# A change to a kernel

A Trainium2 kernel in raw Bass. Each change is traced through the code before it is run; then its result is given, and at the end why.

## The inputs

From the reference program:

~~~python
D_MODEL = 1024
BATCH = 1
SEQ = 256
DEPTH = 1
N_META = 16
EPS = 1e-6
SB_HEADS = 8
SB_HEAD_DIM = D_MODEL // 16
SB_WIDTH = SB_HEADS * SB_HEAD_DIM
SB_BLOCK = 128
GLA_HEADS = 4
GLA_DV = D_MODEL // 8
GLA_DK = GLA_DV // 2
GLA_WIDTH = GLA_HEADS * GLA_DV
GLA_KW = GLA_HEADS * GLA_DK
GLA_GATE_RANK = 16
GLA_TAU = 16.0
GLA_CHUNK = 64
MIX_WIDTH = SB_WIDTH + GLA_WIDTH
IN_SPLITS = [SB_WIDTH, SB_WIDTH, SB_WIDTH, GLA_KW, GLA_KW, GLA_WIDTH, GLA_WIDTH, GLA_GATE_RANK]
IN_COLS = sum(IN_SPLITS)
PEER_HEADS = 8
PEER_NKEYS = 128
PEER_TOPK = 16
PEER_QDIM = 128
PEER_HALF = PEER_QDIM // 2
N_EXPERTS = PEER_NKEYS * PEER_NKEYS
PEER_BLOCK = 256
N_HEADS = 8
HEAD_DIM = 128
ATTN_WIDTH = N_HEADS * HEAD_DIM
N_IDX_HEADS = 8
IDX_DIM = 64
TOPK_MAX = 256
CONV_WIDTH = D_MODEL
CONV_K = 3
D_FF = ((8 * D_MODEL // 3 + 255) // 256) * 256
Q_BLOCK = 128
IDX_SCALE = (N_IDX_HEADS ** -0.5) * (IDX_DIM ** -0.5)
PROJ_WIDTH = int(sum(_PROJ_SIZES))
_drawn_inputs = setup_inputs
def setup_inputs(seed=0):
    out = dict(first_inputs(seed))
    for name, value in second_inputs(seed + 1).items():
        if name != "x":
            out[name + "_2"] = value
    return out
def setup_inputs(seed=0):
    import zlib
    import numpy as np
    out = dict(_drawn_inputs(seed))
    spreads = {}
    factors = {'norm_ffn_g_2': 4.068, 'norm_final_g_2': 2.824}
    for name, (base, spread) in spreads.items():
        noise = np.random.default_rng([zlib.crc32(name.encode()), seed]).standard_normal(out[name].shape)
        drawn = base * np.exp(spread * noise) if base else spread * noise
        out[name] = __import__('jax').numpy.asarray(drawn.astype(out[name].dtype))
    for name, factor in factors.items():
        out[name] = (out[name] * factor).astype(out[name].dtype)
    return out
~~~

## The kernel

This version passes the check below. Parts that the changes do not touch are left out, as marked.

~~~python
import math
from contextlib import ExitStack
import numpy as np
import concourse.bass as bass
from concourse import mybir
F32 = mybir.dt.float32
F32R = mybir.dt.float32r
BF16 = mybir.dt.bfloat16
U32 = mybir.dt.uint32
ALU = mybir.AluOpType
ACT = mybir.ActivationFunctionType
AX = mybir.AxisListType
P = 128
D = 1024
C = D // P
META = 16
REAL = 256
T = META + REAL
EPS = 1e-6
SB_HEADS, SB_DIM = 8, 64
GLA_HEADS, GLA_DK, GLA_DV = 4, 64, 128
# ... lines 22 to 26 left out
PH, NKEYS, TOPK = 8, 128, 16
CHAINS = 2 * PH
# ... lines 29 to 43 left out
BLOCK = 1024
RING = 4
# ... lines 46 to 56 left out
FIRST, COUNT, BLOCKS = stages()
SMALL = {}
# ... lines 59 to 62 left out
    SMALL[_name] = (_at, _n)
    _at += _n
SMALL_COLS = _at
KEYS_COLS = PH * NKEYS
KIWI_COLS = C * (2 * IDX_DIM + IDX_HEADS)
TILE0 = {}
# ... lines 69 to 72 left out
    TILE0[_name] = _at
# ... lines 74 to 82 left out
VALUE_AT = [512, 768, 0, 256]
# ... lines 84 to 87 left out
def build(nc, stream, rows_dram, small_dram, keys_dram, kiwi_dram, gain_dram, x_dram, gain_rows_dram, meta_2_dram, out_dram):
    with ExitStack() as ctx:
        def sb(name, shape, dt=F32):
            return ctx.enter_context(nc.sbuf_tensor(name, shape, dt))
        def sem(name):
            return ctx.enter_context(nc.semaphore(name))
        ps = ctx.enter_context(nc.psum_tensor("ps", [P, 8, 512], F32))
        work = sb("work", [P, WORK])
        ring = sb("ring", [P, RING, BLOCK])
        res = sb("res", [P, C, T])
        w_hi = sb("w_hi", [P, RING, BLOCK], F32R)
# ... lines 99 to 102 left out
        peer_root = sb("peer_root", [P, 2])
        small = sb("small", [P, SMALL_COLS])
        ones = sb("ones", [P, P])
        eps = sb("eps", [P, 1])
# ... lines 107 to 115 left out
        var, rstd = spare[:, 0:T], spare[:, T:2 * T]
        def tokens_of(x, n):
            return x[:, 0:C * n].rearrange("p (c t) -> p c t", c=C)
# ... lines 119 to 148 left out
        vtok = one["vtok"].rearrange("p (k n) -> p k n", k=3)
        kbd = one["kbd"].rearrange("p (n t) -> p n t", n=4)
        zm = one["zm"].rearrange("p (h n) -> p h n", h=9)
# ... lines 152 to 174 left out
        sq1 = one["sq"]
# ... lines 176 to 187 left out
        peer_x = (tokens_of(x_peer, REAL), tokens_of(x_lo, REAL))
# ... lines 189 to 216 left out
        landed = [sem(f"landed{i}") for i in range(RING)]
        block_begun, w_hi_ready, w_lo_ready = sem("block_begun"), sem("w_hi_ready"), sem("w_lo_ready")
        x_hi_ready, x_lo_ready = sem("x_hi_ready"), sem("x_lo_ready")
        keys_landed, kiwi_landed = sem("keys_landed"), sem("kiwi_landed")
        x_landed = [sem(f"x_landed{i}") for i in range(4)]
        small_landed, stored = sem("small_landed"), sem("stored")
        zeroed, consts = sem("zeroed"), sem("consts")
        vec_step, act_step, pool_step = sem("vec_step"), sem("act_step"), sem("pool_step")
        tile_ready = sem("tile_ready")
        tile_taken = [sem(f"tile_taken{i}") for i in range(BANKS)]
        squares_ready, folded, sum_ready, root_ready, normed = (
            sem(n) for n in ("squares_ready", "folded", "sum_ready", "root_ready", "normed"))
        glr_ready, glr_taken, gate_logits_ready, gate_biased, gate_soft = (
            sem(n) for n in ("glr_ready", "glr_taken", "gate_logits_ready", "gate_biased",
                             "gate_soft"))
        kbd_ready, z0_ready, z_ready, z_taken, soft_ready, sp_ready, s_ready, d_ready, a_ready = (
            sem(n) for n in ("kbd_ready", "z0_ready", "z_ready", "z_taken", "soft_ready", "sp_ready",
                             "s_ready", "d_ready", "a_ready"))
        vbd_ready, sb_out_ready, sb_mixed, pe_used_sp = (
            sem(n) for n in ("vbd_ready", "sb_out_ready", "sb_mixed", "pe_used_sp"))
        z0_taken, q_zeroed = sem("z0_taken"), sem("q_zeroed")
        k_wide, wide_ready, wide_taken, mix_hi, mix_lo = (
            sem(n) for n in ("k_wide", "wide_ready", "wide_taken", "mix_hi", "mix_lo"))
        head_sq, head_sum, head_logged, head_rooted = (
            sem(n) for n in ("head_sq", "head_sum", "head_logged", "head_rooted"))
        q_exp_in, q_exp, q_decayed, k_exp, k_decayed, k_used = (
            sem(n) for n in ("q_exp_in", "q_exp", "q_decayed", "k_exp", "k_decayed", "k_used"))
        gla_masked, gla_out_ready, silu_ready, gla_mixed = (
            sem(n) for n in ("gla_masked", "gla_out_ready", "silu_ready", "gla_mixed"))
        residual, meta_values_ready = sem("residual"), sem("meta_values_ready")
        key_scores_ready, key_scores_taken, tops_shifted, tops_exp, experts_chosen, gates_ready = (
            sem(n) for n in ("key_scores_ready", "key_scores_taken", "tops_shifted", "tops_exp",
                             "experts_chosen", "gates_ready"))
        row_landed = [sem(f"row_landed{i}") for i in range(ROWS)]
        row_used, dotted, diag_ready, x_turned = (
            sem(n) for n in ("row_used", "dotted", "diag_ready", "x_turned"))
        gains_landed = sem("gains_landed")
        tok_scaled, tok_rooted, tok_kept, tok_normed, tok_turned, kept_turned, tok_squared = (
# ... lines 255 to 262 stand in the diff
        logits_ready, masked_ready, probs_ready, probs_scaled, probs_turned, turned_taken = (
            sem(n) for n in ("logits_ready", "masked_ready", "probs_ready", "probs_scaled",
                             "probs_turned", "turned_taken"))
        attn_ready, attn_taken, conv_ready, sigmoid_ready, conv_gated, mixed_ready = (
            sem(n) for n in ("attn_ready", "attn_taken", "conv_ready", "sigmoid_ready", "conv_gated",
                             "mixed_ready"))
        vis_ready = sem("vis_ready")
        gain_landed, down_ready, final_step, final_rooted, out_ready = (
            sem(n) for n in ("gain_landed", "down_ready", "final_step", "final_rooted", "out_ready"))
# ... lines 272 to 274 left out
        def split_hi(act, b, turn=None):
            if b >= BLOCKS:
                return
            t, k = (0, b % RING) if turn is None else (turn, b % RING)
            act.wait_ge(landed[k], t * 16 + 16 * (b // RING + 1))
            if turn is not None or b >= RING:
                act.wait_ge(block_begun, t * RING + (b - RING + 2))
            nc.scalar.activation(w_hi[:, k, :], ring[:, k, :], ACT.Copy).then_inc(w_hi_ready, 1)
        def split_lo(dve, b, turn=None):
            if b >= BLOCKS:
                return
            t, k = (0, b % RING) if turn is None else (turn, b % RING)
            dve.wait_ge(w_hi_ready, t * RING + (b + 1))
            nc.vector.tensor_tensor(w_lo[:, k, :], ring[:, k, :], w_hi[:, k, :].bitcast(F32),
                                    ALU.subtract).then_inc(w_lo_ready, 1)
        def operand_hi(act, n, src, ready, value, each=1, halves=(0, 1)):
            tokens = src.shape[2]
            for half in halves:
# ... lines 293 to 295 left out
                nc.scalar.activation(x_parts[tokens][0][:, c, :], src[:, c, :], ACT.Copy).then_inc(x_hi_ready, 1)
# ... lines 297 to 309 left out
        def tile_is_taken(eng, g):
            eng.wait_ge(tile_taken[BANK[g]], ORD[g] + 1)
        def tiles_are_taken(eng, g):
            for bank in range(BANKS):
                if BEFORE[g][bank]:
                    eng.wait_ge(tile_taken[bank], BEFORE[g][bank])
# ... lines 316 to 321 left out
        def _(sp):
            for piece in range(4):
                sp.dma_start(res[:, 2 * piece:2 * piece + 2, :].rearrange("p c t -> p (c t)"),
                             x_dram[:, 2 * T * piece:2 * T * (piece + 1)]).then_inc(x_landed[piece], 16)
            sp.dma_start(small[:, :], small_dram).then_inc(small_landed, 16)
# ... lines 327 to 403 left out
        def _(pe):
# ... lines 405 to 411 left out
            def column_block(b, g, tokens, turn=0, tile_turn=None, owed=False, operand=None, skip=0, parts=None, low_first=False):
# ... lines 413 to 420 left out
                for n, (c, part) in enumerate(products):
# ... lines 422 to 426 left out
                    if n == 0 or n == 1 and owed:
                        last.then_inc(block_begun, 1)
                    if low_first and n == C - 1:
                        last.then_inc(mix_lo_read, 1)
                last.then_inc(tile_ready, 1)
            def columns(name, tokens, operand, owed=False):
                b0, g0, n = FIRST[name], TILE0[name], COUNT[name]
# ... lines 434 to 442 left out
            def value_blocks(name, between=None):
# ... lines 444 to 447 left out
                for n in range(COUNT[name] // 2):
# ... lines 449 to 451 left out
                    for j in range(3):
# ... lines 453 to 455 left out
                        for c in range(C):
                            hi = w_hi[:, k:k + 2, c * P:(c + 1) * P]
                            lo = w_lo[:, k:k + 2, c * P:(c + 1) * P]
                            if j == 0:
                                i = mm(out[0:PAIR], x_meta[:, c, :, :], hi, start=c == 0, stop=False)
                                if c == 0:
                                    i.then_inc(block_begun, 1)
                                last = mm(out[0:PAIR], x_meta[:, c, :, :], lo, start=False, stop=c == C - 1)
                                if c == 0 and n:
                                    last.then_inc(block_begun, 1)
# ... lines 466 to 524 left out
            def suffix_sums(h):
                pe.wait_ge(sp_ready, h + 1)
                if h < 8:
# ... lines 528 to 533 left out
                    mm(ps[:, 7, P:2 * P], ones[:, 0:P], s[:, 2 * P:W], start=False, stop=True,
                       skip_group_check=True).then_inc(s_ready, 1)
# ... lines 536 to 542 left out
            def meta_values(half):
# ... lines 544 to 548 left out
                cols = slice(256 * half, 256 * half + 256)
                mm(ps[:, 5, cols], one["rep"][0:PAIR, :], vtok[0:PAIR, 0, cols], start=True,
                   stop=True).then_inc(meta_values_ready, 1)
            def gla_values():
                tiles_are_taken(pe, TILE0["w_in_values"] + 6)
                pe.wait_ge(gla_masked, 4)
                for h in range(GLA_HEADS):
                    o = ps[:, 2 + h // 2, 256 * (h % 2):256 * (h % 2) + 256]
                    cols = slice(512 + GLA_DV * h, 512 + GLA_DV * h + GLA_DV)
                    mm(o, vtok[:, 1, cols], A[:, h, 0:2 * P], start=True, stop=False)
                    mm(o[:, P:2 * P], vtok[:, 2, cols], A[:, h, 2 * P:W], start=False, stop=False)
                    last = mm(o, vtok[0:PAIR, 0, cols], A0[0:PAIR, h, :], start=False, stop=True)
                last.then_inc(gla_out_ready, 1)
            def gla_sums():
                pe.wait_ge(d_ready, 9)
                pe.wait_ge(head_sq, 1)
                for j in range(2):
                    last = mm(ps[:, 6 + j, :], ones[:, 0:P], sqh[:, 512 * j:512 * j + 512], start=True, stop=True)
                last.then_inc(head_sum, 1)
            def sb_values(half):
                if half:
                    tiles_are_taken(pe, TILE0["w_out"])
                else:
                    tiles_are_taken(pe, TILE0["w_in_values"] + 9)
                    pe.wait_ge(a_ready, 9)
                pe.wait_ge(vbd_ready, half + 1)
# ... lines 575 to 581 stand in the diff
            def sb_sums(half):
                pe.wait_ge(head_logged, 1)
                pe.wait_ge(head_sq, half + 2)
                mm(ps[:, 6 + half, :], one["blk64"], sqh[:, 512 * half:512 * half + 512], start=True,
                   stop=True).then_inc(head_sum, 1)
            def mixing(p):
                if p == 0:
                    tiles_are_taken(pe, 12)
# ... lines 590 to 614 left out
            b0, g0 = FIRST["w_out"], TILE0["w_out"]
            mh, ml = x_parts[REAL]
            def mix_pass(k, step):
                pe.wait_ge(mix_hi, step + 1)
                pe.wait_ge(mix_lo, step + 1)
                out, slot = bank_of(g0 + k)[:, 0:REAL], (b0 + k) % RING
                first = None
                for c in ((4, 5, 6, 7), (0, 1), (2, 3))[step]:
# ... lines 623 to 630 stand in the diff
                        first.then_inc(block_begun, 1)
                    last.then_inc(tile_ready, 1)
            for step in range(3):
                for k in range(RING):
                    if step == 0:
                        parts_ready(b0 + k)
                        bank_is_free(pe, g0 + k)
                    mix_pass(k, step)
                    if step == 0 and k == 0:
                        sb_sums(1)
            for k in range(RING, 8):
                column_block(b0 + k, g0 + k, REAL, low_first=k == 7)
            xn2 = tokens_of(sq1, REAL)
            def turn_tokens(t, bank):
                for c in range(C):
                    last = nc.tensor.transpose(ps[:, bank + c // 4, P * (c % 4):P * (c % 4) + P],
                                               xn2[:, c, P * t:P * t + P], ident[:, :])
                last.then_inc(x_turned, 1)
            def key_scores(h):
                tile_is_taken(pe, TILE0["w_peer_q"] + h)
# ... lines 651 to 659 left out
            b0, g0 = FIRST["w_peer_q"], TILE0["w_peer_q"]
            def first_query_block():
                parts_ready(b0)
                bank_is_free(pe, g0)
                out, k = bank_of(g0)[:, 0:REAL], b0 % RING
                for c in range(C - 1):
                    pe.wait_ge(peer_hi, c + 1)
                    i = mm(out, w_hi[:, k, c * P:(c + 1) * P], peer_x[0][:, c, :], start=c == 0, stop=False)
                    if c == 0:
                        i.then_inc(block_begun, 1)
                    mm(out, w_lo[:, k, c * P:(c + 1) * P], peer_x[0][:, c, :], start=False, stop=False)
                for c in range(C - 1):
                    pe.wait_ge(peer_lo, c + 1)
                    mm(out, w_hi[:, k, c * P:(c + 1) * P], peer_x[1][:, c, :], start=False, stop=False)
                c = C - 1
                pe.wait_ge(peer_hi, C)
                mm(out, w_hi[:, k, c * P:(c + 1) * P], peer_x[0][:, c, :], start=False, stop=False)
                mm(out, w_lo[:, k, c * P:(c + 1) * P], peer_x[0][:, c, :], start=False, stop=False)
# ... lines 678 to 709 stand in the diff
                    mm(ps[:, Y_BANK[t] + c // 4, P * (c % 4):P * (c % 4) + P],
                       res[:, c, META + P * t:META + P * t + P], ident[:, :], start=c % 4 == 0, stop=False,
                       skip_group_check=True)
            def add_row(n):
                t, k = n // (SLOTS // 2), n % (SLOTS // 2)
                pe.wait_ge(diag_ready, n + 1)
                for j in range(2):
                    last = mm(ps[:, Y_BANK[t] + j, :], diag[:, n % DIAGS, :],
                              gathered[:, n % ROWS, D + 512 * j:D + 512 * j + 512],
                              start=False, stop=k == SLOTS // 2 - 1, skip_group_check=True)
# ... lines 720 to 738 left out
                                               route["scaled"][:, P * c:P * c + P], ident[:, :])
                last.then_inc(kept_turned, 1)
            pe.wait_ge(key_scores_taken, PH)
            open_rows(0)
            for n in range(SLOTS):
# ... lines 744 to 749 stand in the diff
                elif n == SLOTS // 2 + 20:
                    turn_kept(0)
                elif n == SLOTS // 2 + 26:
                    turn_meta()
            def open_sums(chunks):
                for c in chunks:
                    tile_is_taken(pe, TILE0["w_out_2"] + c)
                    for t in range(2):
                        mm(ps[:, 4 + 2 * t + c // 4, P * (c % 4):P * (c % 4) + P],
                           res[:, c, META + P * t:META + P * t + P], ident[:, :], start=c % 4 == 0, stop=True,
                           skip_group_check=True)
# ... lines 761 to 776 left out
            b0, g0 = FIRST["w_in_2_features"], TILE0["w_in_2_features"]
# ... lines 778 to 829 left out
            def attention_values(n):
# ... lines 831 to 835 left out
                cols = slice(P * h, P * h + P)
# ... lines 837 to 841 left out
            b0, g0 = FIRST["w_in_2_gates"], TILE0["w_in_2_gates"]
# ... lines 843 to 867 left out
            with pe.Fori(0, turns) as i:
                for k in range(RING):
                    first, _ = row_tile(b0 + k, 0, i, HIDDEN0 + k)
                    first.then_inc(block_begun, 1)
# ... lines 872 to 877 left out
        def _(act):
            a = nc.scalar.activation
            steps = [0]
            def link(ins):
                steps[0] += 1
                ins.then_inc(act_step, 1)
                act.wait_ge(act_step, steps[0])
            def square(src, sq, piece):
                c = slice(2 * piece, 2 * piece + 2)
                a(sq[:, c, :], src[:, c, :], ACT.Square).then_inc(squares_ready, 1)
            def root(k):
# ... lines 889 to 892 left out
                a(rstd[:, 0:n], rstd[:, 0:n], ACT.Exp, scale=-0.5).then_inc(root_ready, 1)
            def take(g, out, tokens, turn=0, rows=P):
                act.wait_ge(tile_ready, turn + g + 1)
                a(out, bank_of(g)[0:rows, 0:tokens], ACT.Copy).then_inc(tile_taken[BANK[g]], 1)
            def ahead(b, turn=None):
                split_hi(act, b + LEAD, turn)
# ... lines 899 to 905 left out
            for piece in range(4):
                act.wait_ge(x_landed[piece], 16)
# ... lines 908 to 914 left out
            def gate_softness():
# ... lines 916 to 918 left out
                a(gl, gl, ACT.Ln, bias=1.0).then_inc(gate_soft, 1)
            def decays():
                act.wait_ge(q_exp_in, 1)
                a(dq, dq, ACT.Exp).then_inc(q_exp, 1)
# ... lines 923 to 929 left out
                for j in range(2):
                    i = a(kx[:, j, :], bcum[:, j, META:META + P], ACT.Exp, scale=-1.0,
                          bias=bcum[:, j, META + P - 1:META + P])
                i.then_inc(q_exp, 1)
            def own_decay(n):
# ... lines 935 to 939 left out
                a(ke[:, n % KEY_BUFS, :], bcum[:, j, at:at + P], ACT.Exp, scale=-1.0,
                  bias=bcum[:, j, mid:mid + 1]).then_inc(k_exp, 1)
            def take_wide():
                act.wait_ge(wide_ready, 1)
                for j in range(2):
                    a(A[:, 2 * j:2 * j + 2, P:2 * P].rearrange("p e (i s) -> p e i s", s=SUB),
                      ps[:, 4, REAL * j:REAL * j + REAL].rearrange("p (i e s) -> p e i s", e=2, s=SUB),
                      ACT.Copy).then_inc(wide_taken, 1)
                    a(A0[0:PAIR, 2 * j:2 * j + 2, :].rearrange("p e (i s) -> p e i s", s=SUB),
                      ps[0:PAIR, 6 + j, :].rearrange("p (i e s) -> p e i s", e=2, s=SUB),
                      ACT.Copy).then_inc(wide_taken, 1)
            a(x_meta[:, :, 0, :], tokens_of(sq1, T)[:, :, 0:META], ACT.Copy).then_inc(meta_hi, 1)
            act.wait_ge(glr_ready, 1)
            a(one["glrT"][0:GLA_RANK, :], ps[0:GLA_RANK, 6, 0:T], ACT.Copy).then_inc(glr_taken, 1)
# ... lines 954 to 966 left out
            def softness(n, cols):
# ... lines 968 to 976 left out
                a(s, s, ACT.Ln, bias=1.0).then_inc(soft_ready, 1)
            def weights(n, cols):
                act.wait_ge(d_ready, n + 1)
                a(zm[:, n, 0:cols], zm[:, n, 0:cols], ACT.Exp).then_inc(a_ready, 1)
            def head_squares(part, src, ready, at):
                act.wait_ge(ready, at)
                a(part, src, ACT.Square).then_inc(head_sq, 1)
            def head_root(k, part, src, width):
                act.wait_ge(head_sum, k + 1)
                a(part, src, ACT.Ln, scale=1.0 / width, bias=eps[:, 0:1]).then_inc(head_logged, 1)
                act.wait_ge(head_logged, k + 1)
                a(part, part, ACT.Exp, scale=-0.5).then_inc(head_rooted, 1)
            def two_banks(x):
                return x.rearrange("p (b n) -> p b n", b=2)
            def mixed_hi(c, ready, at):
                act.wait_ge(ready, at)
                a(x_parts[REAL][0][:, c, :], mix[:, c, :], ACT.Copy).then_inc(mix_hi, 1)
            for s in range(16):
# ... lines 995 to 998 left out
                else:
# ... lines 1000 to 1003 left out
                    if n % 2 == 0:
                        cols = VALUE_AT[n // 3]
                        rows = P if n % 3 else PAIR
                        take(TILE0["w_in_values"] + n, vtok[0:rows, n % 3, cols:cols + 2 * COLS], 2 * COLS, rows=rows)
# ... lines 1008 to 1010 left out
                    weights(s - 3, W if s < 11 else REAL)
                if s == 12:
                    head_squares(two_banks(sqh), ps[:, 2:4, :], gla_out_ready, 1)
                    tiles_are_taken(act, 16)
                    a(sil, feat[:, 12:16, META:], ACT.Silu).then_inc(silu_ready, 1)
# ... lines 1016 to 1043 stand in the diff
                  ps[:, 4:6, REAL * (h % 2):REAL * (h % 2) + REAL].rearrange("p x (t k) -> p t x k", t=2),
                  ACT.Copy).then_inc(key_scores_taken, 1)
            def take_query(h):
                take(TILE0["w_peer_q"] + h, qp[:, h, :], REAL)
            def gain_tokens(begin, end):
# ... lines 1049 to 1072 stand in the diff
                g = route["gate"][:, TOPK * c:TOPK * c + TOPK]
# ... lines 1074 to 1079 stand in the diff
                link(a(route["gelu"][:, n:n + 1], route["dot"][:, n:n + 1], ACT.Gelu, scale=peer_root[:, t:t + 1]))
                if n % TOPK == 0:
                    act.wait_ge(gates_ready, n // TOPK + 1)
                link(a(route["coef"][:, n:n + 1], route["gelu"][:, n:n + 1], ACT.Copy,
                       scale=route["gate"][:, n:n + 1]))
                if n >= DIAGS:
                    act.wait_ge(row_used, n - DIAGS + 1)
                a(diag[:, n % DIAGS, :], ident[:, :], ACT.Copy,
                  scale=route["coef"][:, n:n + 1]).then_inc(diag_ready, 1)
            stats = route["stats"].rearrange("p (t k) -> p t k", t=3)
            def token_squares(t):
                act.wait_ge(tok_scaled, t + 1)
                squared = gathered[:, 0, 0:D] if t else route["sc"][:, 2 * NKEYS:2 * NKEYS + D]
                link(a(squared.rearrange("p (b n) -> p b n", b=2), ps[:, (4, 2)[t]:(4, 2)[t] + 2, :],
                       ACT.Square, scale=D ** -0.5, accum_out=stats[:, t, 0:1]))
# ... lines 1095 to 1098 left out
            def second_root(t):
                act.wait_ge(tok_squared, t + 1)
                link(a(stats[:, t, 5:6], stats[:, t, 1:2], ACT.Ln, scale=stats[:, t, 3:4], bias=eps[:, 0:1]))
                a(stats[:, t, 6:7], stats[:, t, 5:6], ACT.Exp, scale=-0.5,
                  bias=stats[:, t, 4:5]).then_inc(tok_rooted, 1)
                a(stats[:, t, 7:8], stats[:, t, 2:3], ACT.Exp, scale=-0.5).then_inc(tok_rooted, 1)
            def meta_root():
# ... lines 1106 to 1108 left out
                link(a(stats[0:META, 2, 2:3], stats[0:META, 2, 0:1], ACT.Ln, bias=eps[0:META, 0:1]))
                a(stats[0:META, 2, 6:7], stats[0:META, 2, 2:3], ACT.Exp, scale=-0.5).then_inc(tok_rooted, 1)
            xn_late = tokens_of(sq_late, T)
# ... lines 1112 to 1116 left out
            def part_hi(at, half, tokens, signal):
                src, c = turned_part(half, tokens)
                act.wait_ge(tok_turned, at)
                a(x_parts[T][0][:, c, tokens], src, ACT.Copy).then_inc(signal, 1)
            def part_copy(half, tokens, signal, at):
                act.wait_ge(signal, at)
# ... lines 1123 to 1130 stand in the diff
                coefficient(n)
                if s == 12 and c + 2 < CHAINS:
                    nc.scalar.preload_act_table_set("natural_log_exp_and_others")
                    top_exp(c + 2)
                    if n == SLOTS // 2 + 12:
# ... lines 1136 to 1149 left out
                elif n == SLOTS // 2 + 31:
                    part_copy(0, slice(0, META), early_lo, 3)
                    act.wait_ge(xn_copied, 3)
                    a(x_meta[:, :, 0, :], xn_late[:, :, 0:META], ACT.Copy).then_inc(meta_hi, 1)
# ... lines 1154 to 1160 left out
            b0, g0 = FIRST["w_in_2_features"], TILE0["w_in_2_features"]
# ... lines 1162 to 1165 left out
            sq = tokens_of(sq_late, T)
# ... lines 1167 to 1173 left out
            a(two["kidup"], ps[:, 4, 0:T], ACT.Copy).then_inc(kiwi_taken, 1)
            a(two["wi"], ps[:, 5, 0:16], ACT.Copy, scale=IDX_SCALE).then_inc(kiwi_taken, 1)
# ... lines 1176 to 1194 left out
            def turned(n):
# ... lines 1196 to 1200 left out
                end = P * (t + 2)
                a(pT[:, n % 2, P:end], ps[:, 5, P:end], ACT.Copy).then_inc(turned_taken, 1)
            def outputs(n):
                t, q = n // 2, n % 2
                act.wait_ge(attn_ready, 4 * (n + 1))
                a(ya[:, 4 * q:4 * q + 4, P * t:P * t + P],
                  ps[:, 6 + n % 2, :].rearrange("p (h m) -> p h m", h=4), ACT.Copy).then_inc(attn_taken, 1)
# ... lines 1208 to 1233 left out
            act.wait_ge(tile_ready, TILE0["w_out_2"])
# ... lines 1235 to 1243 left out
            b0, g0 = FIRST["w_gate_up_2"], TILE0["w_gate_up_2"]
# ... lines 1245 to 1258 left out
            def row_operand(src, b, turn=None):
                ahead(b, turn)
                k = b % RING
                a(x_hi[:, k * REAL:(k + 1) * REAL], src, ACT.Copy).then_inc(x_hi_ready, 1)
# ... lines 1263 to 1270 left out
            for t in range(2):
# ... lines 1272 to 1275 left out
                a(final_rstd[:, t:t + 1], final_sum[:, t:t + 1], ACT.Ln, scale=1.0 / D,
                  bias=eps[:, 0:1]).then_inc(final_step, 1)
                act.wait_ge(final_step, 2 * t + 2)
                a(final_rstd[:, t:t + 1], final_rstd[:, t:t + 1], ACT.Exp, scale=-0.5).then_inc(final_rooted, 1)
        @block.vector
        def _(dve):
            v = nc.vector
            steps = [0]
            def link(ins):
                steps[0] += 1
                ins.then_inc(vec_step, 1)
                dve.wait_ge(vec_step, steps[0])
            tt, ts, stt = v.tensor_tensor, v.tensor_scalar, v.scalar_tensor_tensor
            def fold(k, sq, piece):
                n = T if k == 0 else REAL
                dve.wait_ge(squares_ready, 4 * k + piece + 1)
                if piece:
                    link(tt(sq[:, 0:2, :], sq[:, 0:2, :], sq[:, 2 * piece:2 * piece + 2, :], ALU.add))
                if piece == 3:
                    tt(var[:, 0:n], sq[:, 0, :], sq[:, 1, :], ALU.add).then_inc(folded, 1)
# ... lines 1296 to 1314 left out
            def ahead(b, turn=None):
                split_lo(dve, b + LEAD, turn)
# ... lines 1317 to 1325 left out
            for piece in range(4):
                dve.wait_ge(x_landed[piece], 16)
# ... lines 1328 to 1337 left out
            def gate_bias():
                dve.wait_ge(gate_logits_ready, 1)
                bg = SMALL["b_gate"][0]
                for j in range(2):
                    ts(gx[:, j, :], ps[:, 4 + j, 0:T], small[:, bg + j:bg + j + 1], None,
                       ALU.add).then_inc(gate_biased, 1)
# ... lines 1344 to 1355 left out
            def decayed_queries():
# ... lines 1357 to 1368 left out
                for r in (1, 0):
                    tt(km[:, :, r, :], km[:, :, 0, :], feat[:, 10:12, 0:META], ALU.mult).then_inc(k_wide, 1)
                tt(kx, kx, feat[:, 10:12, META:META + P], ALU.mult).then_inc(k_wide, 1)
# ... lines 1372 to 1379 left out
            def meta_keys():
                tiles_are_taken(dve, 8)
                for h in range(8):
                    rows = slice(64 * (h % 2), 64 * (h % 2) + 64)
                    i = v.tensor_copy(kbd[rows, h // 2, META * h:META * h + META], feat[rows, 4 + h // 2, 0:META])
                    link(i) if h < 7 else i.then_inc(kbd_ready, 1)
            def own_masks():
                dve.wait_ge(consts, CONSTS)
                dve.wait_ge(k_used, 2 * SUBS)
                for j in range(2):
                    for half in range(2):
                        cols = slice(2 * P * half, 2 * P * half + P)
# ... lines 1392 to 1411 left out
            def scaled(n):
                if n < 8:
                    dve.wait_ge(z_ready, n + 1)
                    stt(zm[:, n, :], ps[:, 5, 0:W], SB_DIM ** -0.5, one["hide"], ALU.mult,
                        ALU.add).then_inc(z_taken, 1)
                else:
                    dve.wait_ge(z0_ready, 1)
                    ts(zm[:, n, 0:REAL], ps[:, 4, 0:REAL], SB_DIM ** -0.5, None, ALU.mult).then_inc(z0_taken, 1)
            def softplus(n, cols):
# ... lines 1421 to 1423 left out
                stt(sp_[:, n % 2, 0:cols], zm[:, n, 0:cols], 0.0, soft[:, n % 2, 0:cols], ALU.max,
                    ALU.add).then_inc(sp_ready, 1)
            def log_weight(n, cols):
                dve.wait_ge(s_ready, n + 1)
                bank = 4 if n == 8 else 7
                tt(zm[:, n, 0:cols], zm[:, n, 0:cols], ps[:, bank, 0:cols], ALU.subtract).then_inc(d_ready, 1)
            def meta_value_blocks(half):
                cols = slice(256 * half, 256 * half + 256)
                dve.wait_ge(meta_values_ready, half + 1)
                tt(one["vbd"][:, cols], ps[:, 5, cols], one["bdm"][:, cols], ALU.mult).then_inc(vbd_ready, 1)
# ... lines 1434 to 1441 left out
            def gla_normed():
                dve.wait_ge(head_rooted, 1)
                tt(mix[:, 4:8, :], mix[:, 4:8, :], rh[:, 1, :].rearrange("p (h t) -> p h t", h=4),
                   ALU.mult).then_inc(gla_mixed, 1)
            def sb_normed(half):
                at = SMALL["sb_norm"][0]
                dve.wait_ge(head_rooted, half + 2)
                for c in range(2 * half, 2 * half + 2):
                    i = stt(mix[:, c, :], ps[:, 4 + half, 256 * (c % 2):256 * (c % 2) + 256],
                            small[:, at + c:at + c + 1], rh[:, 0, 256 * c:256 * c + 256], ALU.mult, ALU.mult)
                i.then_inc(sb_mixed, 1)
            def mixed_lo(c, at):
                dve.wait_ge(mix_hi, at)
                tt(x_parts[REAL][1][:, c, :], mix[:, c, :], x_parts[REAL][0][:, c, :].bitcast(F32),
                   ALU.subtract).then_inc(mix_lo, 1)
            for s in range(16):
                if s < 4:
                    ahead(12 + s)
                    if s % 2:
# ... lines 1461 to 1473 stand in the diff
                    softplus(s - 1, W if s < 9 else REAL)
                if s < 8:
# ... lines 1476 to 1493 stand in the diff
                dve.wait_ge(tile_ready, g + 1)
                tt(res[:, n, META:], res[:, n, META:], bank_of(g)[:, 0:REAL], ALU.add).then_inc(
                    tile_taken[BANK[g]], 1)
            gain2 = SMALL["norm2"][0]
            def query_lo(c):
# ... lines 1499 to 1516 stand in the diff
            hi, lo = R["hi"].bitcast(U32), R["lo"].bitcast(U32)
            cand = R["cand"]
            eq1, eq2 = (R[k].rearrange("p (s a) -> p s a", a=TOPK) for k in ("eq1", "eq2"))
            digits = iota[:, 0:TOPK].unsqueeze(1).broadcast_to([P, TOPK, TOPK])
            STEPS = 18
# ... lines 1522 to 1530 left out
            def route_step(c, step):
# ... lines 1532 to 1534 left out
                if step == 0:
                    dve.wait_ge(key_scores_taken, c % PH + 1)
# ... lines 1537 to 1584 left out
                else:
                    stt(expert[:, TOPK * c:TOPK * c + TOPK], R["i1"], float(NKEYS), R["i2"], ALU.mult,
                        ALU.add).then_inc(experts_chosen, 1)
            def gates(c, step):
                g = R["gate"][:, TOPK * c:TOPK * c + TOPK]
                if step == 0:
                    dve.wait_ge(tops_exp, c + 1)
                    mark(v.reciprocal(R["rsum"][:, c:c + 1], R["sum"][:, c:c + 1]))
                else:
                    settled()
                    ts(g, g, R["rsum"][:, c:c + 1], None, ALU.mult).then_inc(gates_ready, 1)
            def dot(n):
# ... lines 1597 to 1600 left out
                if n == 1:
                    dve.wait_ge(key_scores_ready, PH)
                if n >= 2:
                    dve.wait_ge(dotted, n - 1)
                bank = (6, 0)[t]
                v.tensor_tensor_reduce(
                    R["product"][:, D * (n % 2):D * (n % 2) + D], gathered[:, n % ROWS, 0:D],
                    ps[:, bank:bank + 2, :].rearrange("p b n -> p (b n)"), 1.0, 0.0, ALU.mult, ALU.add,
# ... lines 1609 to 1621 stand in the diff
                dve.wait_ge(row_used, SLOTS // 2 * (t + 1))
                dve.wait_ge(gains_landed, 32)
                tt(R["scaled"], ps[:, (4, 2)[t]:(4, 2)[t] + 2, :].rearrange("p b n -> p (b n)"), gain_f,
                   ALU.mult).then_inc(tok_scaled, 1)
            def square_scaled(t):
                dve.wait_ge(tok_scaled, t + 1)
                v.tensor_tensor_reduce(R["normed"], R["scaled"], R["scaled"], 1.0 / D, 0.0, ALU.mult, ALU.add,
                                       stats[:, t, 1:2]).then_inc(tok_squared, 1)
            def norm_tokens(t):
                dve.wait_ge(tok_rooted, (2, 4)[t])
                for half in range(2):
                    cols = slice(512 * half, 512 * half + 512)
                    stt(R["normed"][:, cols], R["scaled"][:, cols], stats[:, t, 6:7], gain_mix[:, cols], ALU.mult,
# ... lines 1635 to 1644 left out
            def part_lo(half, tokens, ready, at, signal):
# ... lines 1646 to 1650 left out
                tt(x_parts[T][1][:, c, tokens], src, x_parts[T][0][:, c, tokens].bitcast(F32),
                   ALU.subtract).then_inc(signal, 1)
            def take_kept(t, half):
                dve.wait_ge(kept_turned, t + 1)
                v.tensor_copy(res[:, 4 * half:4 * half + 4, META + P * t:META + P * t + P],
                              ps[:, 4 + half, :].rearrange("p (c t) -> p c t", c=4)).then_inc(residual, 1)
# ... lines 1657 to 1666 stand in the diff
                    scale_sums(0)
                elif k == 5:
                    square_scaled(0)
                elif k == 16:
                    norm_tokens(0)
# ... lines 1672 to 1692 left out
            b0, g0 = FIRST["w_in_2_features"], TILE0["w_in_2_features"]
# ... lines 1694 to 1736 left out
            for c in range(C):
# ... lines 1738 to 1748 left out
                link(i) if c < C - 1 else i.then_inc(conv_ready, 1)
# ... lines 1750 to 1801 left out
            b0, g0 = FIRST["w_gate_up_2"], TILE0["w_gate_up_2"]
# ... lines 1803 to 1811 left out
            def row_operand(src, n, b, turn=None):
# ... lines 1813 to 1815 left out
                tt(x_lo[:, part], src, x_hi[:, part].bitcast(F32), ALU.subtract).then_inc(x_lo_ready, 1)
# ... lines 1817 to 1835 left out
def kernel(**inputs):
# ... lines 1837 to 1875 left out
    small = np.concatenate([parts[k].reshape(P, n) for k, (_, n) in SMALL.items()], axis=1)
# ... lines 1877 to 1893 left out
~~~

## The check

Each version is built for the chip and then run in the instruction-level simulator with its race detector on. The run must end, and the outputs must be finite and agree with the reference within bounds. A version can fail by a data race, a semaphore race, a deadlock, NaN or inf, wrong values, a read of memory that it has not written, or a refusal by the build. The simulator fills memory that was never written with NaN and refuses most reads of bytes that still belong to an earlier tile.

## Change 1, to the kernel above

~~~diff
--- before.py
+++ after.py
@@ -255,8 +255,8 @@
             sem(n) for n in ("tok_scaled", "tok_rooted", "tok_kept", "tok_normed", "tok_turned", "kept_turned", "tok_squared"))
         early_hi, early_lo, xn_copied = sem("early_hi"), sem("early_lo"), sem("xn_copied")
         peer_hi, peer_lo, gained = sem("peer_hi"), sem("peer_lo"), sem("gained")
-        peer_squared, peer_summed, peer_logged, peer_rooted, mix_lo_read = (
-            sem(n) for n in ("peer_squared", "peer_summed", "peer_logged", "peer_rooted", "mix_lo_read"))
+        peer_squared, peer_folded, peer_summed, peer_logged, peer_rooted, mix_lo_read = (
+            sem(n) for n in ("peer_squared", "peer_folded", "peer_summed", "peer_logged", "peer_rooted", "mix_lo_read"))
         meta_hi, meta_lo = sem("meta_hi"), sem("meta_lo")
         kiwi_ready, kiwi_taken, idx_ready, idx_taken = (
             sem(n) for n in ("kiwi_ready", "kiwi_taken", "idx_ready", "idx_taken"))
@@ -575,7 +575,9 @@
                 for h in range(4 * half, 4 * half + 4):
                     o = ps[64 * (h % 2):64 * (h % 2) + 64, 4 + h // 4, 256 * (h // 2 % 2):256 * (h // 2 % 2) + 256]
                     cols = slice(64 * h, 64 * h + 64)
-                    mm(o, vtok[:, 1, cols], zm[:, h, 0:2 * P], start=True, stop=False)
+                    i = mm(o, vtok[:, 1, cols], zm[:, h, 0:2 * P], start=True, stop=False)
+                    if h == 4:
+                        i.then_inc(block_begun, 1)
                     mm(o[:, P:2 * P], vtok[:, 2, cols], zm[:, h, 2 * P:W], start=False, stop=False)
                     last = mm(o, one["vbd"][:, cols], zm[:, 8, 0:2 * P], start=False, stop=True)
                 last.then_inc(sb_out_ready, 1)
@@ -623,8 +625,6 @@
                     for w, x in ((w_hi, mh), (w_hi, ml), (w_lo, mh)):
                         last = mm(out, w[:, slot, c * P:(c + 1) * P], x[:, c, :], start=step == 0 and first is None,
                                   stop=step == 2 and c == 3 and w is w_lo)
-                        if step == 0 and k == 0 and c == 4 and w is w_hi:
-                            last.then_inc(block_begun, 1)
                         first = last if first is None else first
                 if step == 2:
                     if k:
@@ -678,32 +678,26 @@
                 pe.wait_ge(peer_lo, C)
                 mm(out, w_hi[:, k, c * P:(c + 1) * P], peer_x[1][:, c, :], start=False,
                    stop=True).then_inc(tile_ready, 1)
-            def sum_squares(begin, end):
-                for c in range(begin, end):
-                    if c % 2 == 0:
-                        pe.wait_ge(peer_squared, c // 2 + 1)
-                    for t in range(2):
-                        last = mm(ps[:, 7, t:t + 1], squares[:, c, P * t:P * t + P], ones[:, 0:1],
-                                  start=c == t == 0, stop=c == C - 1, skip_group_check=True)
-                if end == C:
-                    last.then_inc(peer_summed, 1)
-            squares = tokens_of(sq1, REAL)
+            def sum_squares():
+                pe.wait_ge(peer_folded, 1)
+                for t in range(2):
+                    last = mm(ps[:, 7, t:t + 1], var[:, P * t:P * t + P], ones[:, 0:1], start=t == 0, stop=True,
+                              skip_group_check=True)
+                last.then_inc(peer_summed, 1)
             first_query_block()
-            sum_squares(0, 2)
             pe.wait_ge(keys_landed, 16)
             key_scores(0)
             for h in range(1, PH):
                 column_block(b0 + h, g0 + h, REAL, parts=peer_x)
-                if h == 1:
-                    sum_squares(2, 8)
-                else:
+                if h > 1:
                     key_scores(h - 1)
                 if h == 5:
+                    sum_squares()
+                elif h == 6:
                     pe.wait_ge(gained, C)
+                    pe.wait_ge(peer_rooted, 1)
                     turn_tokens(0, 6)
             key_scores(PH - 1)
-            tiles_are_taken(pe, g0 + PH)
-            turn_tokens(1, 0)
             X_BANK, Y_BANK = (6, 0), (4, 2)
             def open_rows(t):
                 for c in range(C):
@@ -744,6 +738,9 @@
                 if n == SLOTS // 2:
                     open_rows(1)
                 add_row(n)
+                if n == 8:
+                    tiles_are_taken(pe, g0 + PH)
+                    turn_tokens(1, 0)
                 if n == SLOTS // 2 + 18:
                     turn_normed(0, 1)
                     turn_normed(1, 2)
@@ -1016,28 +1013,45 @@
                     nc.scalar.preload_act_table_set("natural_log_exp_and_others")
                 elif s == 14:
                     head_root(0, two_banks(rh[:, 1, :]), ps[:, 6:8, :], GLA_DV)
+            wo, wq = FIRST["w_out"], FIRST["w_peer_q"]
+            gain2 = SMALL["norm2"][0]
+            def query_hi(n):
+                tile_is_taken(act, TILE0["w_out"] + n)
+                a(peer_x[0][:, n, :], res[:, n, META:], ACT.Copy,
+                  scale=small[:, gain2 + n:gain2 + n + 1]).then_inc(peer_hi, 1)
+            def query_squares(piece):
+                c = slice(2 * piece, 2 * piece + 2)
+                a(tokens_of(sq1, REAL)[:, c, :], res[:, c, META:], ACT.Square).then_inc(peer_squared, 1)
             head_squares(sqh[:, 0:512], ps[:, 4, :], sb_out_ready, 1)
+            split_hi(act, wo + 2)
             act.wait_ge(tile_ready, TILE0["w_out"])
             mixed_hi(slice(4, 8), gla_mixed, 1)
             head_root(1, rh[:, 0, 0:512], ps[:, 6, :], SB_DIM)
+            split_hi(act, wo + 3)
             head_squares(sqh[:, 512:1024], ps[:, 5, :], sb_out_ready, 2)
             mixed_hi(slice(0, 2), sb_mixed, 1)
-            ahead(FIRST["w_out"])
             head_root(2, rh[:, 0, 512:1024], ps[:, 7, :], SB_DIM)
-            ahead(FIRST["w_out"] + 1)
             mixed_hi(slice(2, 4), sb_mixed, 2)
-            gain2 = SMALL["norm2"][0]
-            for n in range(8):
-                if n > 1:
-                    ahead(FIRST["w_out"] + n)
-                if n == 7:
-                    ahead(FIRST["w_peer_q"])
-                tile_is_taken(act, TILE0["w_out"] + n)
-                a(peer_x[0][:, n, :], res[:, n, META:], ACT.Copy,
-                  scale=small[:, gain2 + n:gain2 + n + 1]).then_inc(peer_hi, 1)
-                if n % 2:
-                    c = slice(n - 1, n + 1)
-                    a(tokens_of(sq1, REAL)[:, c, :], res[:, c, META:], ACT.Square).then_inc(peer_squared, 1)
+            split_hi(act, wo + 4)
+            query_hi(0)
+            split_hi(act, wo + 5)
+            query_hi(1)
+            query_squares(0)
+            query_hi(2)
+            split_hi(act, wo + 6)
+            query_hi(3)
+            query_squares(1)
+            split_hi(act, wo + 7)
+            query_hi(4)
+            split_hi(act, wq)
+            query_hi(5)
+            query_squares(2)
+            split_hi(act, wq + 1)
+            query_hi(6)
+            split_hi(act, wq + 2)
+            query_hi(7)
+            query_squares(3)
+            split_hi(act, wq + 3)
             def take_scores(h):
                 act.wait_ge(key_scores_ready, h + 1)
                 a(sc[:, h:h + 9:8, :].rearrange("p t (x k) -> p t x k", x=2),
@@ -1049,24 +1063,6 @@
                 for c in range(begin, end):
                     a(tokens_of(sq1, REAL)[:, c, :], res[:, c, META:], ACT.Copy,
                       scale=small[:, gain2 + c:gain2 + c + 1]).then_inc(gained, 1)
-            ahead(FIRST["w_peer_q"] + 1)
-            take_query(0)
-            take_scores(0)
-            ahead(FIRST["w_peer_q"] + 2)
-            for h in range(1, PH):
-                take_query(h)
-                if h > 1:
-                    take_scores(h - 1)
-                if h < 6:
-                    ahead(FIRST["w_peer_q"] + h + 2)
-                if h == 1:
-                    act.wait_ge(peer_summed, 1)
-                    a(peer_root[:, :], ps[:, 7, 0:2], ACT.Ln, scale=1.0 / D, bias=eps[:, 0:1]).then_inc(peer_logged, 1)
-                    act.wait_ge(peer_logged, 1)
-                    a(peer_root[:, :], peer_root[:, :], ACT.Exp, scale=-0.5).then_inc(peer_rooted, 1)
-                if h < 5:
-                    gain_tokens(2 * h - 2, 2 * h)
-            take_scores(PH - 1)
             def top_exp(c):
                 act.wait_ge(tops_shifted, c + 1)
                 act.wait_ge(peer_rooted, 1)
@@ -1074,6 +1070,27 @@
                 t = c // PH
                 a(g, g, ACT.Exp, scale=peer_root[:, t:t + 1],
                   accum_out=route["sum"][:, c:c + 1]).then_inc(tops_exp, 1)
+            take_query(0)
+            take_scores(0)
+            split_hi(act, wq + 4)
+            for h in range(1, PH):
+                take_query(h)
+                if h < 6:
+                    split_hi(act, wq + h + 4)
+                if h > 1:
+                    take_scores(h - 1)
+                if h == 4:
+                    act.wait_ge(peer_folded, 1)
+                    gain_tokens(0, 4)
+                elif h == 5:
+                    gain_tokens(4, C)
+                    act.wait_ge(peer_summed, 1)
+                    a(peer_root[:, :], ps[:, 7, 0:2], ACT.Ln, scale=1.0 / D, bias=eps[:, 0:1]).then_inc(peer_logged, 1)
+                    act.wait_ge(peer_logged, 1)
+                    a(peer_root[:, :], peer_root[:, :], ACT.Exp, scale=-0.5).then_inc(peer_rooted, 1)
+            top_exp(0)
+            take_scores(PH - 1)
+            top_exp(1)
             def coefficient(n):
                 act.wait_ge(dotted, n + 1)
                 t = n // (SLOTS // 2)
@@ -1123,8 +1140,6 @@
                 src, c = turned_part(half, tokens)
                 a(xn_late[:, c, tokens], src, ACT.Copy).then_inc(xn_copied, 1)
             act.wait_ge(consts, CONSTS)
-            for c in range(2):
-                top_exp(c)
             nc.scalar.preload_act_table_set("gelu_and_others")
             for n in range(SLOTS):
                 c, s = n // TOPK, n % TOPK
@@ -1461,13 +1476,17 @@
                         take_feature(12 + s)
                 else:
                     n = s - 4
-                    if n % 3 == 0:
+                    if n % 3 == 0 and n < 9:
                         ahead(FIRST["w_in_values"] + 2 * (n // 3))
                         ahead(FIRST["w_in_values"] + 2 * (n // 3) + 1)
                     if n % 2:
                         cols = VALUE_AT[n // 3]
                         rows = P if n % 3 else PAIR
                         take(TILE0["w_in_values"] + n, vtok[0:rows, n % 3, cols:cols + 2 * COLS], 2 * COLS, rows=rows)
+                    if n == 9:
+                        meta_value_blocks(0)
+                        split_lo(dve, FIRST["w_out"])
+                        split_lo(dve, FIRST["w_out"] + 1)
                 if 2 <= s < 11:
                     log_weight(s - 2, W if s < 10 else REAL)
                 if 1 <= s < 10:
@@ -1476,18 +1495,17 @@
                     scaled(s)
                 if s == 1:
                     scaled(8)
-                elif s == 13:
-                    meta_value_blocks(0)
                 elif s == 14:
                     gla_gated()
+                    gla_normed()
+            wo, wq = FIRST["w_out"], FIRST["w_peer_q"]
             meta_value_blocks(1)
-            gla_normed()
             mixed_lo(slice(4, 8), 1)
+            split_lo(dve, wo + 2)
             sb_normed(0)
+            split_lo(dve, wo + 3)
             mixed_lo(slice(0, 2), 2)
-            ahead(FIRST["w_out"])
             sb_normed(1)
-            ahead(FIRST["w_out"] + 1)
             mixed_lo(slice(2, 4), 3)
             def add_tile(name, n):
                 g = TILE0[name] + n
@@ -1499,18 +1517,26 @@
                 dve.wait_ge(peer_hi, c + 1)
                 stt(peer_x[1][:, c, :], res[:, c, META:], small[:, gain2 + c:gain2 + c + 1],
                     peer_x[0][:, c, :].bitcast(F32), ALU.mult, ALU.subtract).then_inc(peer_lo, 1)
-            for n in range(8):
-                if n > 1:
-                    ahead(FIRST["w_out"] + n)
-                if n == 7:
-                    dve.wait_ge(mix_lo_read, 1)
-                    for c in range(4):
-                        query_lo(c)
+            add_tile("w_out", 0)
+            add_tile("w_out", 1)
+            for n in range(2, 7):
+                split_lo(dve, wo + n + 2)
                 add_tile("w_out", n)
+            split_lo(dve, wq + 1)
+            dve.wait_ge(mix_lo_read, 1)
+            for c in range(4):
+                query_lo(c)
+            add_tile("w_out", 7)
             for c in range(4, C):
                 query_lo(c)
-            for n in range(2):
-                ahead(FIRST["w_peer_q"] + n)
+            split_lo(dve, wq + 2)
+            split_lo(dve, wq + 3)
+            def fold_squares():
+                sq = tokens_of(sq1, REAL)
+                for piece in range(1, 4):
+                    dve.wait_ge(peer_squared, piece + 1)
+                    link(tt(sq[:, 0:2, :], sq[:, 0:2, :], sq[:, 2 * piece:2 * piece + 2, :], ALU.add))
+                tt(var[:, 0:REAL], sq[:, 0, :], sq[:, 1, :], ALU.add).then_inc(peer_folded, 1)
             R = route
             v1, v2_ = R["v"][:, 0:TOPK], R["v"][:, TOPK:2 * TOPK]
             ix, pos = R["ix"].bitcast(U32), R["pos"].bitcast(U32)
@@ -1609,13 +1635,13 @@
                     R["dot"][:, n:n + 1]).then_inc(dotted, 1)
             for step in range(STEPS):
                 route_step(0, step)
-            for n in range(2, PH):
-                ahead(FIRST["w_peer_q"] + n)
-                for step in range(3 * (n - 2), 3 * (n - 1)):
-                    route_step(1, step)
-            for c in range(2):
-                gates(c, 0)
-                gates(c, 1)
+            for n in range(4, 10):
+                split_lo(dve, wq + n)
+                if n == 4:
+                    fold_squares()
+                else:
+                    for step in range(STEPS * (n - 5) // 5, STEPS * (n - 4) // 5):
+                        route_step(1, step)
             stats = route["stats"].rearrange("p (t k) -> p t k", t=3)
             xn_late = tokens_of(sq_late, T)
             def scale_sums(t):
@@ -1657,10 +1683,13 @@
             for n in range(SLOTS):
                 c, s = n // TOPK, n % TOPK
                 dot(n)
+                if n == 0:
+                    gates(0, 0)
+                    gates(0, 1)
                 if c + 2 < CHAINS:
                     for step in ((0, 1), (2, 3))[s] if s < 2 else (s + 2,):
                         route_step(c + 2, step)
-                if c and c + 1 < CHAINS and s in (2, 3):
+                if c + 1 < CHAINS and s in (2, 3):
                     gates(c + 1, s - 2)
                 k = n - SLOTS // 2
                 if k == 3:
~~~

### Trace

1. Hunks in order.
 - Semaphores: adds `peer_folded`.
 - `sb_values`: the `h == 4` matmul into PSUM bank 5 increments `block_begun`.
 - `mix_pass`: removes the `block_begun` increment at step 0, k 0, c 4.
 - PE `sum_squares`: two matmuls from `var` into bank 7 instead of sixteen from `squares`; it moves to h = 5. `turn_tokens(0, 6)` moves to h = 6 behind `peer_rooted`, and `turn_tokens(1, 0)` moves into the row loop at n = 8.
 - ACT w_out/w_peer_q section: `ahead` becomes explicit `split_hi`; squares and `query_hi` are unrolled.
 - ACT: `gain_tokens` moves to h = 4 and 5, the root to h = 5, `top_exp(0)` and `top_exp(1)` to around the last `take_scores`.
 - DVE value loop: n = 9 calls `meta_value_blocks(0)` and the splits of wo and wo+1; `gla_normed` moves to s = 14.
 - DVE w_out: explicit `split_lo`, `add_tile`, `query_lo` order; adds `fold_squares` (in place in sq1, result in `var`).
 - DVE routing steps re-paced; `gates(0)` and `gates(1)` move into the row loop.

2. Split coverage. Old ACT calls were `ahead(wo)` up to `ahead(wq + 7)`, with `ahead(b)` splitting b + LEAD. New ACT calls run wo+2, wo+3, wo+4 to wo+7, wq to wq+4, then `wq + h + 4` for h = 1..5, ending at wq+9. With LEAD 2 both lists are the same. DVE gives wo, wo+1 (at n = 9), wo+2, wo+3, then `wo + n + 2` for n = 2..6 (wo+4 to wo+8 = wq), wq+1, wq+2, wq+3, and wq+4 to wq+9. No block is skipped or doubled, and both lists ascend as `w_hi_ready` requires.

3. `block_begun` accounting. The wait is `act.wait_ge(block_begun, t * RING + (b - RING + 2))` with t = 0 and RING 4: block b needs count b-2, meaning block b-3 has begun and block b-4 is finished. So the convention is count b+1 once block b has begun. Does the changed code keep it across the value blocks?
 The values form 8 blocks (12 tiles, three per pair, so four pairs). With F the first, wo = F+8. Pair n at j = 0, c = 0 does `i.then_inc(block_begun, 1)` always and `last.then_inc(block_begun, 1)` only `if c == 0 and n`. Pair 0 adds 1, giving F+1; pairs 1, 2 and 3 add 2 each, giving F+3, F+5, F+7 = wo-1. One increment is left owed, as with the parameter `owed` of `column_block`, which adds a second increment at n == 1.

4. How the old code paid it: `if step == 0 and k == 0 and c == 4 and w is w_hi:` inside `for w, x in ((w_hi, mh), (w_hi, ml), (w_lo, mh))`. Two of the three products have `w is w_hi`, so this line fired twice: wo-1 became wo+1. The new line `if h == 4: i.then_inc(block_begun, 1)` fires once, since h runs 0..3 in half 0 and 4..7 in half 1. The count becomes wo.

5. Could a left-out line in the value blocks or in `mixing` supply the missing one? Call X the count before w_out, leaving the moved increment aside. If X were wo, the old count after step 0 opened would be wo+2, exactly what `split_hi(wo + 4)` waits for. Old ACT issued that split right after `mixed_hi(slice(2, 4), ...)`, while step 2, k = 0 still had to read slot wo % 4 of `w_hi` with nothing to order them. That would be a race in a version that passes. If X were below wo-1, the old `split_hi(wo + 3)`, which needs wo+1 and precedes `mixed_hi(slice(2, 4))`, would have had no source. So X = wo-1, as the printed increments give.

6. Following the new order by hand. ACT: head squares, then `split_hi(act, wo + 2)` needs count wo. `sb_values(1)` reaches wo at h = 4, so this passes. Then `mixed_hi(slice(4, 8), gla_mixed, 1)` brings `mix_hi` to 1, then `head_root(1)`, then `split_hi(act, wo + 3)`, which waits for wo+1. The count is wo.
 Next source on PE: `if step == 2: if k: first.then_inc(block_begun, 1)`, first at step 2, k = 1. Before that PE must pass `pe.wait_ge(mix_hi, step + 1)`: step 1 needs `mix_hi` 2, step 2 needs 3. The second increment is `mixed_hi(slice(0, 2), sb_mixed, 1)`, which stands after `split_hi(act, wo + 3)` in ACT's program. ACT waits for PE and PE waits for ACT. The body of `parts_ready` is left out; if it waits for the split of block wo+3, PE stops earlier still, at step 0, k = 3. The cycle closes without it.

7. Could another engine break the cycle? `block_begun` is incremented in the printed code by PE matmuls only, and the later ones (`column_block` for k ≥ 4, `first_query_block`) come after step 2 on PE. The Trainium skill's PSUM page states that matmuls start and complete in program order, so no later one can arrive first. DVE stops as well: `split_lo(dve, wo + 3)` waits on `w_hi_ready` wo+4, which ACT's blocked split would raise. Nothing frees them.

8. Remaining places, briefly. `fold_squares` works in place on sq1 and waits for `peer_squared` 2, 3, 4; each `query_squares` adds one, four in all. `gain_tokens` overwrites sq1 only after `act.wait_ge(peer_folded, 1)`, and `peer_folded` rises on the last add, which reads the folded sums. That write-after-read closes.

9. The new `sum_squares`: `start=t == 0` clears the bits of bank 7 on all quadrants written; t = 1 has its column's bit clear and overwrites. Columns 0 and 1 both come out right under the zero-region rule of the skill's PSUM page. Values are unharmed.

10. `turn_tokens(0, 6)` at h = 6 fills banks 6 and 7; bank 7 holds the sums that ACT reads with Ln. The added `pe.wait_ge(peer_rooted, 1)` follows that Ln through `peer_logged`, so this read is finished. `gained` reaches C = 8 by `gain_tokens(0, 4)` and `(4, C)`. At h = 5 ACT waits for `peer_summed`, which PE raises after its block 5 and `key_scores(4)`; ACT's `take_scores(4)` comes before that wait, so no new cycle appears there.

11. Moving `turn_tokens(1, 0)` to n = 8: `dot(n)` reads bank 0 for t = 1, from n = SLOTS // 2. How that dot waits for `x_turned` is in left-out lines 1597 to 1600, so it is not judged.

12. Weighing. The owed increment of `block_begun` is paid once where it was paid twice, so ACT stops at `split_hi(act, wo + 3)` and PE at the latest at step 1 of the mixing on `mix_hi` 2. This holds on every schedule and comes before any of the peer rearrangement runs. The forecast is a deadlock.

Verdict before the run: it deadlocks (chance of passing: 4 in 100).

### Result

The version deadlocked.

~~~text
DeadlockException: Deadlock detected!
simulate(): machine quiescent with 27 timeline(s) still parked — deadlock:
  core 0 I-12538: parked on SemWait { wait: SyncWait { sync_type: semaphore, id: 106, ant_name: Some("w_lo_ready"), wait_mode: sem_ge_reg, wait_value: None, wait_reg: Some("SP_tmp_69") }, receive_overhead_ns: 0 }
  core 0 I-172: parked on SemWait { wait: SyncWait { sync_type: semaphore, id: 177, ant_name: Some("experts_chosen"), wait_mode: sem_ge_imm, wait_value: Some(1), wait_reg: None }, receive_overhead_ns: 8 }
  core 0 I-2164: parked on SemWait { wait: SyncWait { sync_type: semaphore, id: 157, ant_name: Some("head_sq"), wait_mode: sem_ge_imm, wait_value: Some(3), wait_reg: None }, receive_overhead_ns: 29 }
  core 0 I-6565: parked on SemWait { wait: SyncWait { sync_type: semaphore, id: 104, ant_name: Some("block_begun"), wait_mode: sem_ge_imm, wait_value: Some(25), wait_reg: None }, receive_overhead_ns: 8 }
[cut]
~~~

## Why change 1 failed

Another version passed the same check. Against the failing version:

~~~diff
--- before.py
+++ after.py
@@ -576,7 +576,7 @@
                     o = ps[64 * (h % 2):64 * (h % 2) + 64, 4 + h // 4, 256 * (h // 2 % 2):256 * (h // 2 % 2) + 256]
                     cols = slice(64 * h, 64 * h + 64)
                     i = mm(o, vtok[:, 1, cols], zm[:, h, 0:2 * P], start=True, stop=False)
-                    if h == 4:
+                    if h in (4, 5):
                         i.then_inc(block_begun, 1)
                     mm(o[:, P:2 * P], vtok[:, 2, cols], zm[:, h, 2 * P:W], start=False, stop=False)
                     last = mm(o, one["vbd"][:, cols], zm[:, 8, 0:2 * P], start=False, stop=True)
~~~

The arithmetic of `block_begun` causes the deadlock. `split_hi` for block b waits for `block_begun` to reach b - RING + 2, which is b - 2. The value blocks leave one increment owed: pair 0 gives 1, pairs 1 to 3 give 2 each, so the count is wo - 1.

The removed line `if step == 0 and k == 0 and c == 4 and w is w_hi:` fired twice, because two of its three products use `w_hi`. Its replacement `if h == 4:` fires once, leaving wo.

ACT then waits in `split_hi(act, wo + 3)` for wo + 1; the message shows this as 25, likely wo = 24. PE is parked on `head_sq` >= 3, the wait of `sb_sums(1)`. The third `head_sq` increment, `head_squares(sqh[:, 512:1024], ...)`, stands behind that split on ACT. PE's next `block_begun` increment comes only at step 2, k = 1. Each waits for the other.

`if h in (4, 5):` restores the second increment, so it cures the fault. Both stand after the value blocks on PE, whose matmuls complete in program order by the Trainium skill. The deciding rule is in the code. A chip would hang too, since the waits alone form the cycle.

The trace in hindsight. Steps 3, 4 and 6 decided it: the removed increment fired twice, the new one once, and the next source lies behind ACT's own wait.

Step 6 is false in "PE stops earlier still, at step 0, k = 3": PE stops after step 0, k = 0, where `sb_sums(1)` waits for `head_sq` 3, as the message shows. The `mix_hi` wait that step 6 used to close the cycle lies further along and is not reached.

Step 5 is false in "Old ACT issued that split right after": the old loop calls `ahead(FIRST["w_out"] + n)` only `if n > 1:`, so `split_hi(wo + 4)` came after `tile_is_taken` for w_out tiles 0 and 1. That wait orders it behind step 2, k = 0, so there was no race and step 5 did not exclude X = wo. The count X = wo - 1 rests on the printed increments of step 3, and is borne out by the message and by the one-increment repair that passes. Step 11 rested on left-out lines, but the passing version keeps that move. The passes closed in steps 8 to 10 also stand in the passing version.

To carry over. When an increment of a running-count semaphore is moved, count how often the old line fired under its loop and condition, and make the new line fire as often before the first wait that needs it.
